# A change to a kernel

A Trainium2 kernel in Tile. Each change is traced through the code before it is run; then its result is given, and at the end why.

## The inputs

From the reference program:

~~~python
D_MODEL = 1024
BATCH = 1
SEQ = 1024
DEPTH = 2
BLOCK = 128
A_HEADS = 8
A_HEAD_DIM = 64
A_WIDTH = A_HEADS * A_HEAD_DIM
DILATED = ((128, 1), (512, 4), (2048, 16))
B_WIDTH = D_MODEL - A_WIDTH
SCONV_WIDTH = 3
IN_SPLITS = (A_WIDTH, A_WIDTH, A_WIDTH, B_WIDTH, B_WIDTH, B_WIDTH)
IN_WIDTH = sum(IN_SPLITS)
RET_HEADS = 4
RET_KDIM = D_MODEL // RET_HEADS
RET_VDIM = 2 * D_MODEL // RET_HEADS
RET_CHUNK = 128
ROPE_BASE = 10000.0
D_FF = 2816
FFN_CONV_WIDTH = 3
EPS = 1e-6
N_EVEN = (DEPTH + 1) // 2
N_ODD = DEPTH // 2
kernel_name = "hybrid_dilated_shortconv_retention_trunk"
_drawn_inputs = setup_inputs
def setup_inputs(seed: int = 0) -> dict:
    key = jax.random.key(seed)
    ks = jax.random.split(key, 24)
    nrm = lambda k, shape, s: jax.random.normal(k, shape, jnp.float32) * s
    gain = lambda k, shape: 1.0 + 0.02 * jax.random.normal(k, shape, jnp.float32)
    D = D_MODEL
    return {
        "x": jax.random.normal(ks[0], (BATCH, SEQ, D), jnp.float32),
        "even_norm": gain(ks[1], (N_EVEN, D)),
        "even_w_in": nrm(ks[2], (N_EVEN, D, IN_WIDTH), D ** -0.5),
        "even_q_gain": gain(ks[3], (N_EVEN, A_HEAD_DIM)),
        "even_k_gain": gain(ks[4], (N_EVEN, A_HEAD_DIM)),
        "even_sconv_w": nrm(ks[5], (N_EVEN, SCONV_WIDTH, B_WIDTH), SCONV_WIDTH ** -0.5),
        "even_w_out": nrm(ks[6], (N_EVEN, A_WIDTH + B_WIDTH, D), (A_WIDTH + B_WIDTH) ** -0.5),
        "odd_norm": gain(ks[7], (N_ODD, D)),
        "ret_wq": nrm(ks[8], (N_ODD, D, RET_HEADS * RET_KDIM), D ** -0.5),
        "ret_wk": nrm(ks[9], (N_ODD, D, RET_HEADS * RET_KDIM), D ** -0.5),
        "ret_wv": nrm(ks[10], (N_ODD, D, RET_HEADS * RET_VDIM), D ** -0.5),
        "ret_wg": nrm(ks[11], (N_ODD, D, RET_HEADS * RET_VDIM), D ** -0.5),
        "ret_gn_gain": gain(ks[12], (N_ODD, RET_HEADS, RET_VDIM)),
        "ret_wo": nrm(ks[13], (N_ODD, RET_HEADS * RET_VDIM, D), (RET_HEADS * RET_VDIM) ** -0.5),
        "ffn_norm": gain(ks[14], (DEPTH, D)),
        "ffn_w_up": nrm(ks[15], (DEPTH, D, 2 * D_FF), D ** -0.5),
        "ffn_conv_w": nrm(ks[16], (DEPTH, FFN_CONV_WIDTH, 2 * D_FF), FFN_CONV_WIDTH ** -0.5),
        "ffn_w_down": nrm(ks[17], (DEPTH, D_FF, D), D_FF ** -0.5),
    }
def setup_inputs(seed=0):
    import zlib
    import numpy as np
    out = dict(_drawn_inputs(seed))
    spreads = {}
    factors = {'even_q_gain': 8.0,
     'even_k_gain': 8.0,
     'odd_norm': 3.258,
     'ret_gn_gain': 6.847,
     'ffn_norm': 2.822}
    for name, (base, spread) in spreads.items():
        noise = np.random.default_rng([zlib.crc32(name.encode()), seed]).standard_normal(out[name].shape)
        drawn = base * np.exp(spread * noise) if base else spread * noise
        out[name] = __import__('jax').numpy.asarray(drawn.astype(out[name].dtype))
    for name, factor in factors.items():
        out[name] = (out[name] * factor).astype(out[name].dtype)
    return out
~~~

## The kernel

This version passes the check below. Parts that the changes do not touch are left out, as marked.

~~~python
from itertools import chain
import numpy as np
import concourse.bass as bass
import concourse.tile as tile
from concourse import mybir
F32 = mybir.dt.float32
F32R = mybir.dt.float32r
AF = mybir.ActivationFunctionType
ALU = mybir.AluOpType
P = 128
T = 1024
D = 1024
NT = T // P
KT = D // P
HALF = 512
DFF = 2816
NFF = DFF // P
AH = 8
EPS = 1e-6
RAW = 5
HL = 7
KH = NFF // 2
AHEAD = 2
LOADS = 4
FILL = (1, 2)
PLAN = "s0 g0 q0 s1 q1 r0 t0 s2 q2 c0 g1 r1 s3 q3 t1 c1 g2 h1 r2 t2 h1 c2 g3 r3 h1 t3 h1 c3 h4"
PLAN_LATE = "d1 t0 d1 c0 r1 d1 t1 d1 c1 d2 q2 h1 r2 d1 t2 d1 q3 h1 c2 r3 h1 t3 h1 c3 h4"
PLAN_DOWN = (
    "a0 d2 a1 d2 a2 d2 a3 d2 A0 d3 b0 b1 B0 A1 B1",
    "d1 t0 d1 c0 d4 t1 c1 d3 h1 d2 b2 A2 B2 b3 h1 t2 c2 h2 A3 B3 t3 c3 h4",
)
SFILL = ((1, 1, 2), (1, 0, 2))
OFILL = ((0, 1, 1, 0), (1, 1, 1, 0))
PAIRS = (((0, 2), (1, 3), (4, 6), (5, 7)), ((0, 4), (1, 5), (2, 6), (3, 7)))
ORDER = tuple(t for p in PAIRS[0] for t in p)
PASSES = ((0, 0), (0, 1), (1, 0))
def _constants():
    ident = np.eye(P, dtype=np.float32)
    delta = np.arange(P)[:, None] - (np.arange(T)[None, :] - (T - P))
    count = np.zeros((P, T), np.int64)
    for window, dil in ((128, 1), (512, 4), (2048, 16)):
        count += (delta >= 0) & (delta % dil == 0) & (delta // dil <= window // dil)
    mask = np.where(count > 0, np.log(np.maximum(count, 1)), -1e30).astype(np.float32)
    tri = np.ones((P, HALF), np.float32)
    tri[:, :P] = np.triu(np.ones((P, P), np.float32))
    half = 128
    inv = np.float32(10000.0) ** (-np.arange(half, dtype=np.float32) / np.float32(half))
    ang = (np.arange(T, dtype=np.float32)[:, None] * inv[None, :]).astype(np.float32).astype(np.float64)
    cos, sin = np.cos(ang).T, np.sin(ang).T
    rot = np.zeros((4, 2, P, 4, HALF), np.float32)
    t = np.arange(T, dtype=np.float64)
    for h in range(4):
        lg = np.log1p(-(2.0 ** (-5.0 - h)))
        dq, dk = np.exp(lg * (t - HALF)), np.exp(lg * (HALF - t)) / 16.0
        for i, tab in enumerate((cos * dq, sin * dq, cos * dk, sin * dk)):
            for s in range(2):
                rot[h, s, :, i, :] = tab[:, s * HALF : (s + 1) * HALF]
    return {"c_ident": ident, "c_mask": mask, "c_tri": tri, "c_rot": rot}
def trunk(tc, a):
    nc = tc.nc
    act, dve, pool, pe, sync = nc.scalar, nc.vector, nc.gpsimd, nc.tensor, nc.sync
    PSUM = bass.MemoryType.PSUM
    uid = [0]
    def nm(s):
        uid[0] += 1
        return f"{s}_{uid[0]}"
    class Pool:
        def __init__(self, name, side="left", space=None):
            kw = {} if space is None else {"space": space}
            if space is None:
                kw["reuse_waits"] = "tile"
            self.cm = tc.tile_pool(name=nm(name), bufs=1, side=side, **kw)
            self.p = self.cm.__enter__()
        def tile(self, shape, tag, bufs=1, dt=F32):
            return self.p.tile(shape, dt, tag=tag, name=nm(tag), bufs=bufs)
        def close(self):
            self.cm.__exit__(None, None, None)
    def psum_pool(name):
        return Pool(name, space=PSUM)
    def f(ap):
        return ap.bitcast(F32)
    def split(hi, lo, src, eng=None):
        act.copy(hi, src)
        (eng or pool).tensor_tensor(lo, src, f(hi), ALU.subtract)
    cp = Pool("cp")
    wp = Pool("wp")
    xp = Pool("xp")
    sm = Pool("sm")
    ident = cp.tile([P, P], "ident")
    mhalf = cp.tile([P, 8], "mhalf")
    cols = cp.tile([P, 30], "cols")
    qgain = cp.tile([P, 1], "qgain")
    xb = xp.tile([P, NT, D], "xb")
    def load(src, n=512):
        raw = wp.tile([P, 512], "raw", RAW)
        sync.dma_start(out=raw if n == 512 else raw.rearrange("p (a n) -> p a n", n=n), in_=src)
        return raw
    def hilo(src, into=None, eng=None):
        hl = wp.tile([P, 2, 512], "hl", HL, F32R) if into is None else into
        split(hl[:, 0, :], hl[:, 1, :], src, eng)
        return hl
    def col_block(w, c0, half):
        return load(w[half * 512 : (half + 1) * 512, c0 : c0 + P].rearrange("(a p) n -> p a n", p=P), P)
    def row_block(w, r, c0):
        return load(w[r * P : (r + 1) * P, c0 : c0 + 512])
    def w_cols(w, c0):
        b = [hilo(col_block(w, c0, i)) for i in range(2)]
        return lambda s, k: b[k // 4][:, s, (k % 4) * P : (k % 4 + 1) * P]
    def w_rows(w, r):
        return [hilo(row_block(w, r, hf * 512)) for hf in range(2)]
    def rsqrt_mean(out, ss, n, width):
        pool.tensor_scalar(out, ss, 1.0 / n, EPS, ALU.mult, ALU.add)
        pool.tensor_tensor(out, out, mhalf[:, :width], ALU.pow)
    def row_gains(g, parts):
        for i, t in enumerate(parts):
            sync.dma_start(out=t, in_=g[0:1, i * HALF : (i + 1) * HALF].to_broadcast([P, HALF]))
        return parts
    def inverse_rms(xt, junk):
        ss = sm.tile([P, 1], "ss", 4)
        act.activation(junk, xt, AF.Square, accum_out=ss)
        r = sm.tile([P, 1], "rr", 8)
        rsqrt_mean(r, ss, D, 1)
        return r
    def normed(xt, r, g, xn):
        for i in range(2):
            cs = slice(i * HALF, (i + 1) * HALF)
            dve.scalar_tensor_tensor(xn[:, cs], xt[:, cs], r, g[i], ALU.mult, ALU.mult)
        return xn
    def turn(xn, h, bank):
        pt = bank()
        for k in range(4):
            pe.transpose(pt[:, k * P : (k + 1) * P], xn[:, (4 * h + k) * P : (4 * h + k + 1) * P], ident)
        return pt.rearrange("p (k t) -> p k t", k=4)
    def combine(n, pts, xc, t12, t34):
        ts = slice(n * P, (n + 1) * P)
        b11, b12, b21, b22 = pts
        t1, t2, t3, t4 = (
            t[:, i * HALF : (i + 1) * HALF].rearrange("p (k t) -> p k t", k=4) for t in (t12, t34) for i in range(2)
        )
        def put(b, src, eng):
            split(xc[b][:, 0, :, ts], xc[b][:, 1, :, ts], src, eng)
        act.copy(t4, b12)
        dve.tensor_tensor(t1, t4, b11, ALU.subtract)
        put(0, b11, dve)
        dve.tensor_tensor(t3, b22, t4, ALU.subtract)
        dve.tensor_tensor(t2, b22, t1, ALU.subtract)
        put(2, b22, dve)
        dve.tensor_tensor(t4, t2, b21, ALU.subtract)
        put(1, b21, dve)
        for b, t in ((3, t1), (5, t3), (4, t2), (6, t4)):
            put(b, t, pool)
    def combine_psum(n, pts, xc, t23, b12):
        ts = slice(n * P, (n + 1) * P)
        p11, p12, p21, p22 = pts
        t2, t3, b12 = (t.rearrange("p (k t) -> p k t", k=4) for t in (t23[:, :HALF], t23[:, HALF:], b12[:, :HALF]))
        def put(b, src, eng=dve):
            split(xc[b][:, 0, :, ts], xc[b][:, 1, :, ts], src, eng)
        act.copy(b12, p12)
        put(0, p11)
        dve.tensor_tensor(t3, p22, b12, ALU.subtract)
        put(5, t3, pool)
        dve.tensor_tensor(t2, t3, p11, ALU.add)
        put(4, t2, pool)
        dve.tensor_tensor(p11, b12, p11, ALU.subtract)
        put(2, p22)
        put(1, p21)
        put(3, p11)
        dve.tensor_tensor(p21, t2, p21, ALU.subtract)
        put(6, p21)
    def strassen(w, c1, c2, xc, fp, banks, out, spare=None, lay=0):
        np_ = len(banks)
        width = HALF // np_
        subs = {11: pool, 12: pool, 22: pool} if np_ == 1 else {}
        def product(u, hl, b, first=True):
            for k in range(4):
                for i, (ws, xs) in enumerate(PASSES):
                    pe.matmul(
                        u, hl[:, ws, k * P : (k + 1) * P], xc[b][:, xs, k, cols_],
                        start=(first and k == 0 and i == 0), stop=(k == 3 and i == 2), skip_group_check=True,
                    )
        def half(u, i):
            if lay:
                return u.rearrange("p (b a t) -> p b a t", a=2, b=2)[:, i, ps_ : ps_ + 2 // np_, :]
            return u.rearrange("p (a b t) -> p a b t", a=2, b=2)[:, ps_ : ps_ + 2 // np_, i, :]
        def v(u):
            return u.rearrange("p (a t) -> p a t", t=256)
        def s_tile():
            return fp.tile([P, 512], "s", 3)
        hl = {}
        def weights(name, src, into=None):
            if name not in hl:
                hl[name] = hilo(src, into, subs.get(name, dve))
        for n, bank in enumerate(banks):
            cols_, ps_ = slice(n * width, (n + 1) * width), n
            if n == 0:
                a11 = col_block(w, c1, 0)
                weights(11, a11)
                a21, a22 = col_block(w, c2, 0), col_block(w, c2, 1)
                s1, s2, s3 = s_tile(), s_tile(), s_tile()
                dve.tensor_tensor(s1, a21, a22, ALU.add)
                dve.tensor_tensor(s2, s1, a11, ALU.subtract)
                dve.tensor_tensor(s3, a11, a21, ALU.subtract)
                a12 = col_block(w, c1, 1)
                weights(12, a12)
                if np_ == 2:
                    yield
                u1, u2 = fp.tile([P, T], "u", 4), fp.tile([P, T], "u", 4)
            x, y, wb, z = (bank()[:, :width] for _ in range(4))
            product(x, hl[11], 0)
            act.copy(half(u1, 0), v(x))
            if n == 0:
                weights(22, a22)
            yield
            product(y, hl[12], 1)
            dve.tensor_tensor(half(u1, 0), half(u1, 0), v(y), ALU.add)
            if n == 0:
                weights("s2", s2)
            yield
            product(wb, hl[22], 6)
            if n == 0:
                weights("s1", s1)
                s4 = s_tile()
                dve.tensor_tensor(s4, a12, s2, ALU.subtract)
            yield
            product(x, hl["s2"], 4, False)
            act.copy(half(u1, 1), v(x))
            if n == 0:
# ... lines 228 to 244 left out
    def sweep(lhs, ws, tiles, bank, after=None):
# ... lines 246 to 260 left out
    def run(gen):
        for _ in gen:
            pass
    xtp = Pool("xtp")
    xT = xtp.tile([P, 2, KT, T], "xT", dt=F32R)
    vp = Pool("vp")
    vf = vp.tile([P, NT, HALF], "vf")
    np_ = Pool("nrm", "right")
    w_in = a["even_w_in"][0]
    def load_x(t):
        sync.dma_start(out=xb[:, t, :], in_=a["x"][0, t * P : (t + 1) * P, :])
    load_x(0)
    sync.dma_start(out=ident, in_=a["c_ident"])
    g0 = row_gains(a["even_norm"][0:1], [np_.tile([P, HALF], f"g{i}") for i in range(2)])
    load_x(1)
    r0 = np_.tile([P, P], "r0")
    sync.dma_start(out=r0[0:12, :], in_=a["even_sconv_w"][0].rearrange("k (j c) -> (k j) c", c=P))
    sync.dma_start(out=r0[12:28, :], in_=a["ret_gn_gain"][0].rearrange("h (j c) -> (h j) c", c=P))
    for i, g in enumerate((a["even_q_gain"], a["even_k_gain"])):
        for j in range(2):
            act.dma_start(out=r0[28 + i : 29 + i, j * 64 : (j + 1) * 64], in_=g)
    for t in range(2, 4):
        load_x(t)
# ... lines 284 to 288 left out
    def sconv(k, j):
        return cols[:, 4 * k + j : 4 * k + j + 1]
    def gncol(h, j):
        return cols[:, 12 + 4 * h + j : 13 + 4 * h + j]
    ps = psum_pool("ps1")
    def n_bank():
        return ps.tile([P, 512], "n", 4)
    def n_rows(t):
        xn = np_.tile([P, D], "xn", 2)
        return normed(xb[:, t, :], inverse_rms(xb[:, t, :], xn), g0, xn)
    xn = n_rows(0)
    for t in range(NT):
# ... lines 301 to 308 left out
    pc = n_bank()
    pe.transpose(pc[:, :30], r0[:30, :], ident[:30, :30])
    dve.tensor_copy(cols, pc[:, :30])
    dve.tensor_scalar(qgain, cols[:, 28:29], cols[:, 29:30], 0.125, ALU.mult, ALU.mult)
    def natural(w, c0, half, banks):
        for k in range(KT):
            hl = early.pop(0) if early else hilo(row_block(w, k, c0))
            for t in range(4):
                t0 = (half * 4 + t) * P
                for i, (xs, ws) in enumerate(PASSES):
                    pe.matmul(
                        banks[t], xT[:, xs, k, t0 : t0 + P], hl[:, ws, :],
                        start=(k == 0 and i == 0), stop=(k == KT - 1 and i == 2),
                    )
    flip = [0]
    def four_banks():
        flip[0] ^= 1
        return [ps.tile([P, 512], "nu"[flip[0]], 4) for _ in range(4)]
    xq = xb.rearrange("p (c two) d -> p c two d", two=2)
    for isk in (1, 0):
        for half in range(2):
            banks = four_banks()
            natural(w_in, 512 * isk, half, banks)
            for t in range(4):
                tt = half * 4 + t
                sq = np_.tile([P, 512], "sq", 2)
                act.activation(sq, banks[t], AF.Square)
                ss = np_.tile([P, AH], "ss8", 4)
                dve.tensor_reduce(ss, sq.rearrange("p (h d) -> p h d", h=AH), mybir.AxisListType.X, ALU.add)
                r = np_.tile([P, AH], "rr8", 4)
# ... lines 339 to 354 left out
    msk = tp.tile([P, T], "msk")
    sync.dma_start(out=msk, in_=a["c_mask"])
    def halves(w, c0):
        hl = w_cols(w, c0)
        for hf in range(2):
            u = ps.tile([P, 512], "u", 2)
            for k in range(KT):
                for i, (ws, xs) in enumerate(PASSES):
                    pe.matmul(
                        u, hl(ws, k), xT[:, xs, k, hf * 512 : (hf + 1) * 512],
                        start=(k == 0 and i == 0), stop=(k == KT - 1 and i == 2),
                    )
                yield None
            yield slice(hf * 512, (hf + 1) * 512), u
    def gated_conv(c):
        z = tp.tile([P, T], "z")
# ... lines 371 to 386 left out
    def bank5():
        return ps.tile([P, 512], "s", 5)
    def softmax(qk, qb, fill):
        prs, mx = {}, {}
        tiles = (2 * qb, 2 * qb + 1)
        for i in tiles:
            prs[i] = [tp.tile([P, T], "p", 6) for _ in range(2)]
            mx[i] = [None, None]
        def parts(k0):
            return [(i, min(512, (i + 1) * P - k0)) for i in tiles]
        def scores(group):
            sp = [bank5() for _ in range(2)]
            c = 0
            for i, k0, n in group:
                for j, (qs, ks) in enumerate(PASSES):
                    for h in range(2):
                        hs = slice(h * 64, h * 64 + 64)
                        pe.matmul(
                            sp[h][:, c : c + n], qk[hs, 0, qs, i * P : (i + 1) * P], qk[hs, 1, ks, k0 : k0 + n],
                            start=(j == 0), stop=(j == 2), skip_group_check=True,
                        )
                c += n
            return sp
        def masked(group, sp):
            c = 0
            for i, k0, n in group:
                for h in range(2):
                    m2 = tp.tile([P, 1], "mx", 8)
                    m0 = T - (i + 1) * P + k0
                    dve.tensor_tensor_reduce(
                        prs[i][h][:, k0 : k0 + n], sp[h][:, c : c + n], msk[:, m0 : m0 + n], 1.0,
                        -3e38 if mx[i][h] is None else mx[i][h], ALU.add, ALU.max, m2,
                    )
                    mx[i][h] = m2
                c += n
# ... lines 422 to 429 left out
        for i in tiles:
            nk = (i + 1) * P
            for h in range(2):
                pr_ = prs[i][h]
                ng = tp.tile([P, 1], "ng", 4)
                dve.tensor_scalar(ng, mx[i][h], -1.0, None, ALU.mult)
                dn = tp.tile([P, 1], "dn", 4)
                act.activation(pr_[:, :nk], pr_[:, :nk], AF.Exp, bias=ng, accum_out=dn)
                rd = tp.tile([P, 1], "rd", 4)
# ... lines 439 to 442 left out
    def weigh(probs, vh, st, head, qb, fill):
        h0 = head * 64
        pv = ps.tile([P, 256], "pv")
        def product(ph, blocks):
            for kb, col, n in blocks:
                for s in range(2):
                    pe.matmul(
                        pv[:, 256 - n :], vh[:, kb, head].rearrange("p s d -> p (s d)"),
                        ph[:, s, col : col + n], start=(kb == 0 and s == 0), stop=(kb == 2 * qb + 1 and s == 1),
                    )
        held = None
        for kg in range(qb + 1):
# ... lines 455 to 462 left out
            ph = tp.tile([P, 2, 512], "ph", 2, dt=F32R)
# ... lines 464 to 471 left out
        tmp = tp.tile([64, 256], "pvt", 2)
        act.copy(tmp, pv[64:128, :])
        dve.tensor_tensor(st[h0 : h0 + 64, qb * 256 : (qb + 1) * 256], pv[0:64, :], tmp, ALU.add)
    def heads(pr, fill):
        qk = tp.tile([P, 2, 2, T], "qk", dt=F32R)
# ... lines 477 to 491 left out
    def values(pr):
        vh = tp.tile([P, NT, 2, 2, 64], "vh", dt=F32R)
        vs = vf[:, :, pr * P : (pr + 1) * P].rearrange("p t (h d) -> p t h d", h=2)
        act.copy(vh[:, :, :, 0, :], vs)
        dve.tensor_tensor(vh[:, :, :, 1, :], vs, f(vh[:, :, :, 0, :]), ALU.subtract)
        return vh
    w_out = a["even_w_out"][0]
    mix = {}
    def gather(js, into, src=None):
        for j in js:
            if j == 4:
                hl = [mix["mp"].tile([P, T], "u", 5, F32R) for _ in range(2)]
            else:
                t = into.tile([P, 2, T], "h" if j == 6 else f"ab{j}", dt=F32R)
                hl = [t[:, s, :] for s in range(2)]
            split(*hl, xb[:, j, :] if src is None else src, dve if j in (1, 5, 0, 6) else None)
            mix[j] = hl
            if src is None:
                load_x(j)
    def project(js, tiles, bank, after=None):
        return sweep(
            [lambda s, t, h=mix[j]: h[s][:, t * P : (t + 1) * P] for j in js],
            [w_rows(w_out, (j // 2) + (4 if j % 2 else 0)) for j in js], tiles, bank, after,
        )
    def u_bank():
        return ps.tile([P, 512], "u", 2)
# ... lines 518 to 533 left out
    def fill(n):
        for _ in range(n):
            next(steps, None)
    units = [(pr, qb) for pr in range(4) for qb in range(4)]
    st3 = tp.tile([P, T], "st3")
    at = {"heads": 1, "values": 1, "pairs": 0}
    qk, vh = heads(0, lambda n: None), values(0)
    held = softmax(qk, 0, lambda n: None)
# ... lines 542 to 566 left out
    def o_bank():
        return ps.tile([P, 512], "o", 4)
    def b_bank():
        return ps.tile([P, 512], "b", 4)
# ... lines 571 to 574 left out
    def open_xc(order=(2, 5, 3, 4, 6, 1, 0)):
        for b in order:
            xcp[b] = Pool("xc", "right")
    def close_xc(*parts):
        for b in parts:
            xcp[b].close()
    def xc_tiles():
        return [xcp[b].tile([P, 2, 4, HALF], "xc", dt=F32R) for b in range(7)]
    open_xc()
    def u_tile():
        return mp.tile([P, T], "u", 5)
    def h_tile():
        return mp.tile([P, 2, T], "h", dt=F32R)
    class Norming:
        def __init__(self, g, lay=0, spread=False):
            self.spread = spread
            self.g = row_gains(g, [wk.tile([P, HALF], "g", 2) for _ in range(2)])
            self.pairs = PAIRS[lay]
            self.r, self.rows, self.pts = {}, {}, {}
        def gain(self, t):
            u = self.rows[t] = u_tile()
            for i in range(2):
                cs = slice(i * HALF, (i + 1) * HALF)
                pool.tensor_tensor(u[:, cs], xb[:, t, cs], self.g[i], ALU.mult)
        def play(self, plan, xc=None, sweep=None, head=None):
            for what, n in plan.split():
                n = int(n)
                if what in "sdh":
                    for _ in range(2 if what == "s" else n):
                        next(head if what == "h" else sweep)
                elif what in "qab":
                    for i in {"q": (0, 1), "a": (0,), "b": (1,)}[what]:
                        t = self.pairs[n][i]
                        self.r[t] = inverse_rms(xb[:, t, :], wk.tile([P, T], "s", 3, mybir.dt.bfloat16))
                elif what == "g":
                    for t in self.pairs[n]:
                        self.gain(t)
                elif what in "rAB":
                    for i in {"r": (0, 1), "A": (0,), "B": (1,)}[what]:
                        t = self.pairs[n][i]
                        if not self.spread:
                            self.rows[t] = normed(xb[:, t, :], self.r[t], self.g, u_tile())
                        elif i:
                            dve.tensor_scalar(self.rows[t], self.rows[t], self.r[t], None, ALU.mult)
                        else:
                            act.mul(self.rows[t], self.rows[t], self.r[t])
                elif what == "t":
                    self.pts[n] = [turn(self.rows[t], h, b_bank) for h in range(2) for t in self.pairs[n]]
                else:
                    (combine_psum if self.spread else combine)(n, self.pts[n], xc, u_tile(), u_tile())
    def first_block(w, c1, c2, xc, lay=0):
        us = []
        def spare():
            return h_tile().rearrange("p s (a n) -> p (s a) n", a=2)[:, :2, :]
        return strassen(w, c1, c2, xc, Both, (o_bank, b_bank), us, spare, lay), us
    class Both:
        @staticmethod
        def tile(shape, tag, bufs):
            return u_tile() if tag == "u" else wk.tile(shape, tag, bufs)
    xc = xc_tiles()
    nrm = Norming(a["ffn_norm"][0:1], spread=True)
    head = first_block(a["ffn_w_up"][0], 0, NFF * P, xc)
    nrm.play(PLAN, xc, project((4, 6), ORDER, o_bank), head[0])
    dp = Pool("dp", space=bass.MemoryType.DRAM)
    hs = dp.tile([NFF, P, T], "hs")
    ts = dp.tile([KH, P, HALF], "ts")
    def down_steps(w):
# ... lines 642 to 644 left out
        def rows(j, k):
            if len(pools) == 1 and k == 3:
                close_xc(6, 4, 3, 5, 2)
                pools.append(Pool("qb"))
            t = pools[-1].tile([P, T], "h", 6 if k < 3 else 2 * KH - 6)
            sync.dma_start(out=t, in_=hs[j * KH + k])
            return t
        def raw():
            return wp.tile([P, HALF], "raw", RAW)
        def rhs(i, j, k):
            return row_block(w, i * KH + k, j * HALF)
        def hl_tile():
            count[0] += 1
            if count[0] % 5 < 3:
                return wp.tile([P, 2, 512], "hl", HL, F32R)
            return mp.tile([P, 2, 512], "u", 5, F32R)
        def both(src, eng=dve):
            return hilo(src, hl_tile(), eng)
        def s_tile():
            return wk.tile([P, HALF], "s", 3)
        def add(o, x, y, op):
            dve.tensor_tensor(o, x, y, op)
            return o
        def load_12(k):
            left[k], right[k] = rows(0, k), rows(1, k)
            return rhs(0, 0, k), rhs(1, 0, k)
        def make_12(k, b11, b21):
            a11, a21, a12, a22 = (t[k][:, i * HALF : (i + 1) * HALF] for t in (left, right) for i in range(2))
            p1 = both(a11), both(b11)
            s1 = kept[k] = pools[k >= 3].tile([P, HALF], "s1", 3 if k < 3 else KH - 3)
            add(s1, a21, a22, ALU.add)
            p2 = both(a12), both(b21)
            add(a21, a11, a21, ALU.subtract)
            return [p1, p2]
        def load_56(k):
            return rhs(0, 0, k), rhs(0, 1, k), rhs(1, 1, k)
        def make_56(k, b11, b12, b22):
            a11, s1 = left[k][:, :HALF], kept[k]
            t1 = add(s_tile(), b12, b11, ALU.subtract)
            p5 = both(s1), both(t1)
            add(s1, s1, a11, ALU.subtract)
            t2 = add(a11, b22, t1, ALU.subtract)
            return [p5, (both(s1), both(t2))]
        def load_37(k):
            return rhs(1, 1, k), rhs(0, 1, k), rhs(1, 0, k)
        def make_37(k, b22, b12, b21):
            a12, s3 = right[k][:, :HALF], left[k][:, HALF:]
            s4 = add(a12, a12, kept[k], ALU.subtract)
            p3 = both(s4), both(b22)
            t3 = add(s_tile(), b22, b12, ALU.subtract)
            p7 = both(s3), both(t3)
            t4 = left[k][:, :HALF]
            add(t4, b21, t4, ALU.subtract)
            act.dma_start(out=ts[k], in_=t4)
            return [p3, p7]
        pair = []
        def quarter(src, k):
            if k % 2 == 0:
                pair.append(wp.tile([P, 2, 512], "hl", HL, F32R))
            hl = pair[-1][:, :, k % 2 * 256 : k % 2 * 256 + 256]
            split(hl[:, 0, :], hl[:, 1, :], src, dve)
            return hl
        def load_4(k):
            return ()
        def make_4(k):
            return [(quarter(right[k][:, HALF : HALF + 256], k), hilo(left[k][:, :HALF], None, dve))]
        def load_4b(k):
            t4, a22 = raw(), raw()
            sync.dma_start(out=t4, in_=ts[k])
            sync.dma_start(out=a22[:, :256], in_=hs[KH + k, :, HALF + 256 : T])
            return t4, a22
        def make_4b(k, t4, a22):
            return [(quarter(a22[:, :256], k), hilo(t4, None, dve))]
        x, y = [o_bank() for _ in range(4)], [b_bank() for _ in range(4)]
        def product(l, r, banks, cols, start, stop):
            for o, c in zip(banks, cols):
                for i, (ls, ws) in enumerate(PASSES):
                    pe.matmul(
                        o, l[:, ls, c * P : (c + 1) * P], r[:, ws, :],
                        start=(start and i == 0), stop=(stop and i == 2), skip_group_check=True,
                    )
        def evict(banks, t0, j):
            for n, o in enumerate(banks):
                c = xb[:, t0 + n, j * HALF : (j + 1) * HALF]
                dve.tensor_tensor(c, c, o, ALU.add)
        four, two = range(4), range(2)
        groups = (
            (load_12, make_12, [(x, four, True), (y, four, True)], [(y, 0, 0), (x, 0, 0)]),
            (load_56, make_56, [(y, four, True), (x, four, False)], [(y, 4, 1), (x, 0, 1)]),
            (load_37, make_37, [(y, four, False), (x, four, False)], [(y, 0, 1), (x, 4, 1)]),
            (load_4, make_4, [(x[:2], two, False)], [(x[:2], 4, 0)]),
# ... lines 736 to 760 left out
    def ffn(l, xc, head, lay, tail):
        w_up, w_down = a["ffn_w_up"][l], a["ffn_w_down"][l]
        cc = wk.tile([P, 132], "cc")
        cw = a["ffn_conv_w"][l].rearrange("k (j c) -> k j c", c=P)
        def conv_columns():
            rows = u_tile()
            sync.dma_start(out=rows[:88, :P], in_=cw[0:2].rearrange("k j c -> (k j) c"))
            sync.dma_start(out=rows[:44, P : 2 * P], in_=cw[2])
            pc = o_bank()
            pe.transpose(pc[:, :88], rows[:88, :P], ident[:88, :88])
            pe.transpose(pc[:, 88:132], rows[:44, P : 2 * P], ident[:44, :44])
            dve.tensor_copy(cc, pc[:, :132])
        def wcol(k, j):
            return cc[:, 44 * k + j : 44 * k + j + 1]
        def conv(j, us):
            cs = u_tile(), u_tile()
            for jj, u, c in ((NFF + j, us[1], cs[1]), (j, us[0], cs[0])):
                act.mul(c, u, wcol(2, jj))
                for d in (1, 2):
                    dve.scalar_tensor_tensor(c[:, d:], u[:, :-d], wcol(2 - d, jj), c[:, d:], ALU.mult, ALU.add)
            act.activation(cs[0], cs[0], AF.Silu)
            dve.tensor_tensor(cs[0], cs[0], cs[1], ALU.mult)
            return cs[0]
        held = []
        def store():
            for j, h in held:
                act.dma_start(out=hs[j], in_=h)
            held.clear()
        done = [0]
        def advance(n):
            for _ in range(n):
                next(d[0])
            done[0] += n
        def until(g):
            advance(LOADS + g * KH - done[0])
# ... lines 796 to 816 left out
    def to_ret(until, down):
        until(3)
        nrm = Norming(a["odd_norm"][0:1], 1)
        nrm.play(PLAN_DOWN[0], sweep=down)
        open_xc((6, 2, 5, 3, 4, 1, 0))
        nxt["xc"] = xc_tiles()
        nxt["head"] = first_block(a["ret_wq"][0], 0, P, nxt["xc"], 1)
        nrm.play(PLAN_DOWN[1], nxt["xc"], down, nxt["head"][0])
    ffn(0, xc, head, 0, to_ret)
    qscr = dp.tile([16, P, 2, 2, HALF], "qscr")
    kscr = dp.tile([4, P, 2, HALF], "kscr")
    scr = dp.tile([16, P, T], "scr")
    vscr = dp.tile([8, P, 2, 4, HALF], "vscr")
    xc = nxt["xc"]
    def values_block(h):
        w = a["ret_wv"][0]
        extra = f(h_tile()).rearrange("p s (a n) -> p (s a) n", a=2)
        def part(i, j, q):
            r, c = j * HALF + q * 256, h * HALF + i * 256
            return load(w[r : r + 256, c : c + 256].rearrange("(a p) n -> p a n", p=P), 256)
        hl = {}
        def weights(name, srcs, eng=dve):
            hl[name] = [hilo(t, None, eng) for t in srcs]
        def banks(kind):
            return [kind() for _ in range(2)]
        def product(u, name, b, first=True):
            for k in range(4):
                for t in range(4):
                    ts, c = slice(t * P, (t + 1) * P), t % 2 * 256
                    for i, (xs, ws) in enumerate(PASSES):
                        pe.matmul(
                            u[t // 2][:, c : c + 256], xc[b][:, xs, k, ts],
                            hl[name][k // 2][:, ws, k % 2 * 256 : k % 2 * 256 + 256],
                            start=(first and k == 0 and i == 0 and t % 2 == 0), stop=(k == 3 and i == 2),
                            skip_group_check=True,
                        )
        def copy(u, bs):
            for i, o in enumerate(bs):
                act.copy(u[:, i * HALF : (i + 1) * HALF], o)
        def add(u, bs, op=ALU.add):
            for i, o in enumerate(bs):
                c = u[:, i * HALF : (i + 1) * HALF]
                dve.tensor_tensor(c, c, o, op)
        def put(u, i, half):
            hi = u_tile().bitcast(F32R)
            for n in range(2):
                c = slice(n * HALF, (n + 1) * HALF)
                act.copy(hi[:, c], u[:, c])
                dve.tensor_tensor(u[:, c].bitcast(F32R), u[:, c], f(hi[:, c]), ALU.subtract)
            for n, t in enumerate((f(hi), u)):
                act.dma_start(
                    out=vscr[2 * h + half, :, n, :, i * 256 : (i + 1) * 256], in_=t.rearrange("p (t c) -> p t c", t=4)
                )
        s1, s2, s3 = ([wk.tile([P, HALF], "s", 3), extra[:, n, :]] for n in range(3))
# ... lines 871 to 908 left out
        yield
        product(z, "s4", 2, False)
        add(u12, z)
        put(u12, 0, 1)
        weights("22", [part(1, 1, q) for q in range(2)], pool)
        yield
        wb = banks(o_bank)
        product(wb, "22", 6)
        add(u21, wb, ALU.subtract)
        put(u21, 1, 0)
        yield
    def rotated(h, s, us):
        for half in range(2):
            tab = u_tile().rearrange("p (a t) -> p a t", a=2)
            sync.dma_start(out=tab, in_=a["c_rot"][h, half, :, 2 * s : 2 * s + 2, :])
            cs, sn = tab[:, 0, :], tab[:, 1, :]
            u0, u1 = (u[:, half * HALF : (half + 1) * HALF] for u in us)
            hl = h_tile().rearrange("p s (a t) -> p s a t", a=2)
            for i, (x, y) in enumerate(((u0, cs), (u1, sn), (u0, sn), (u1, cs))):
                dve.tensor_tensor(f(hl[:, i // 2, i % 2]), x, y, ALU.mult)
            dve.tensor_tensor(u0, f(hl[:, 0, 0]), f(hl[:, 0, 1]), ALU.subtract)
            dve.tensor_tensor(u1, f(hl[:, 1, 0]), f(hl[:, 1, 1]), ALU.add)
            for i, u in enumerate((u0, u1)):
                split(hl[:, 0, i], hl[:, 1, i], u, dve)
                if s == 1 and half == 0:
                    act.dma_start(out=kscr[h, :, i], in_=u)
            act.dma_start(out=qscr[4 * h + 2 * half + s], in_=f(hl))
    rt = {}
    wo = a["ret_wo"][0]
    def fetch_q(h, half):
        q = rt[0].tile([P, 2, 2, HALF], "q", 2, dt=F32R)
        sync.dma_start(out=f(q), in_=qscr[4 * h + 2 * half])
        return q
    def fetch_k(h, half):
        k, kf = rt[1].tile([P, 2, 2, HALF], "k", dt=F32R), None
        sync.dma_start(out=f(k), in_=qscr[4 * h + 2 * half + 1])
        if half == 0:
            kf = rt[1].tile([P, 2, HALF], "kf")
            sync.dma_start(out=kf, in_=kscr[h])
        return k, kf
    SOFF = (0, 512, 896, 1152)
    def scores(q, k):
        sT = rt[3].tile([P, 2, 1280], "sT", dt=F32R)
        for j in range(4):
            n = HALF - j * P
            b = b_bank()
            for d in range(2):
                for i, (ks, qs) in enumerate(PASSES):
                    pe.matmul(
                        b[:, :n], k[:, ks, d, j * P : (j + 1) * P], q[:, qs, d, j * P :],
                        start=(d == 0 and i == 0), stop=(d == 1 and i == 2),
                    )
            t = wk.tile([P, HALF], "s", 3)
            dve.tensor_tensor(t[:, :n], b[:, :n], unit0["tri"][:, :n], ALU.mult)
            split(sT[:, 0, SOFF[j] : SOFF[j] + n], sT[:, 1, SOFF[j] : SOFF[j] + n], t[:, :n], (pool, dve)[j % 2])
        return sT
    def key_rows(kf):
        kn = rt[3].tile([P, 4, HALF], "ky", dt=F32R).rearrange("p t (s d) -> p t s d", s=2)
        for t in range(4):
            pt = b_bank()
            for d in range(2):
                pe.transpose(pt[:, d * P : (d + 1) * P], kf[:, d, t * P : (t + 1) * P], ident)
            act.copy(kn[:, t, 0, :], pt[:, :256])
            dve.tensor_tensor(kn[:, t, 1, :], pt[:, :256], f(kn[:, t, 0, :]), ALU.subtract)
        return kn
    def first_state(kn, v):
        pd = [o_bank(), o_bank()]
        for t in range(4):
            for d in range(2):
                for i, (ks, vs) in enumerate(PASSES):
                    pe.matmul(
                        pd[d], kn[:, t, ks, d * P : (d + 1) * P], v[:, vs, t, :],
                        start=(t == 0 and i == 0), stop=(t == 3 and i == 2),
                    )
        st = rt[3].tile([P, 2, 2, HALF], "st", dt=F32R)
        for d in range(2):
            act.copy(st[:, 0, d, :], pd[d])
            dve.tensor_tensor(st[:, 1, d, :], pd[d], f(st[:, 0, d, :]), ALU.subtract)
        return st
    def outputs(half, q, v, sT, st):
        y = f(rt[3].tile([P, 4, HALF], "ky", dt=F32R))
        held = []
        def scale(t, o, mv, r):
            dve.tensor_scalar(y[:, t, :], o, mv[:, 0:1], r, ALU.subtract, ALU.mult)
        for t in range(4):
            o = b_bank()
            terms = [(sT[:, :, SOFF[j] + (t - j) * P : SOFF[j] + (t - j + 1) * P], v[:, :, j, :]) for j in range(t + 1)]
            if half:
                terms += [(q[:, :, d, t * P : (t + 1) * P], st[:, :, d, :]) for d in range(2)]
            for n, (l, r) in enumerate(terms):
                for i, (ls, rs) in enumerate(PASSES):
                    pe.matmul(
                        o, l[:, ls, :], r[:, rs, :], start=(n == 0 and i == 0), stop=(n == len(terms) - 1 and i == 2)
                    )
            bs, mv, r = rt[3].tile([P, 6], "bs", 3), rt[3].tile([P, 2], "mv", 3), sm.tile([P, 1], "rr", 8)
            dve.bn_stats(bs, o)
            dve.bn_aggr(mv, bs)
            rsqrt_mean(r, mv[:, 1:2], 1, 1)
            held.append((t, o, mv, r))
            fill(OFILL[half][t])
            if t:
                scale(*held.pop(0))
        return y, lambda: scale(*held.pop(0))
    def gated(h, y, gt, last):
        if last:
            t = h_tile()
            yT = [t[:, :, i * HALF : (i + 1) * HALF] for i in range(2)]
            yT += [u_tile().bitcast(F32R).rearrange("p (s t) -> p s t", s=2) for _ in range(2)]
        else:
            t = [yp.tile([P, 2, 2, HALF], f"y{i}", dt=F32R) for i in range(2)]
            yT = [t[c // 2][:, :, c % 2] for c in range(4)]
        for c in range(4):
            pt = b_bank()
            for t in range(4):
                pe.transpose(pt[:, t * P : (t + 1) * P], y[:, t, c * P : (c + 1) * P], ident)
            dve.scalar_tensor_tensor(gt[:, c, :], pt, gncol(h, c), gt[:, c, :], ALU.mult, ALU.mult)
            split(yT[c][:, 0], yT[c][:, 1], gt[:, c, :], (pool, dve)[c % 2])
        return yT
    def wo_sweep(half, h, yT, g, tiles, after=None):
        def lhs(j):
            return lambda s, t: yT[2 * g + j][:, s, (t - 4 * half) * P : (t - 4 * half + 1) * P]
        return sweep(
            [lhs(j) for j in range(2)], [w_rows(wo, h * 4 + 2 * g + j) for j in range(2)], tiles, o_bank, after
        )
    def fetch_v(h, half, queue=act):
        v = rt[4 if half else 2].tile([P, 2, 4, HALF], "v", dt=F32R)
        for s in range(2):
            queue.dma_start(out=f(v[:, s]), in_=vscr[2 * h + half, :, s])
        return v
    def fetch_g(h, half):
        t, ts = rt[3].tile([P, 4, HALF], "gt"), slice(half * HALF, (half + 1) * HALF)
        sync.dma_start(out=t, in_=scr[4 * h : 4 * h + 4, :, ts].rearrange("a p t -> p a t"))
        return t
    unit0 = {}
    def last_block(steps):
        yield next(steps)
        close_xc(0)
        rt[0] = Pool("rt0")
        unit0["q"] = fetch_q(0, 0)
        unit0["tri"] = wk.tile([P, HALF], "g", 2)
        sync.dma_start(out=unit0["tri"], in_=a["c_tri"])
        yield next(steps)
        close_xc(1)
        rt[1] = Pool("rt1")
        unit0["k"] = fetch_k(0, 0)
        yield next(steps)
        close_xc(4)
        rt[2] = Pool("rt2")
        unit0["v"] = fetch_v(0, 0, sync)
        yield from steps
        close_xc(3, 5, 2, 6)
        rt[3] = Pool("rt3")
        rt[4] = Pool("rt4")
    blocks = [((("ret_wq", 0), b_bank), (("ret_wg", 0), o_bank), (("ret_wk", 0), b_bank), (("ret_wg", 2), o_bank), None)] * 4
    for h in range(4):
        for n, block in enumerate(blocks[h]):
            if block is None:
                run(last_block(values_block(h)) if h == 3 else values_block(h))
                continue
            (name, i), kind = block
            c0 = (h * (4 if name == "ret_wg" else 2) + i) * P
            us = []
            steps = strassen(a[name][0], c0, c0 + P, xc, Both, (kind,), us, lay=1)
            if h == n == 0:
                steps, us = nxt["head"]
            run(steps)
            if name != "ret_wg":
                rotated(h, int(name == "ret_wk"), us)
                continue
            for j, u in enumerate(us):
                act.activation(u, u, AF.Silu)
                act.dma_start(out=scr[4 * h + i + j], in_=u)
    yp = Pool("yp")
    units = [(h, half) for h in range(4) for half in range(2)]
    q, (k, kf) = unit0["q"], unit0["k"]
    v, gt = unit0["v"], fetch_g(0, 0)
    steps = iter(())
    for n, (h, half) in enumerate(units):
        more = n + 1 < len(units)
        sT = scores(q, k)
        fill(SFILL[half][0])
        if half == 0:
            kn = key_rows(kf)
            fill(SFILL[half][1])
            st = first_state(kn, v)
        if more:
            q2, (k, kf) = fetch_q(*units[n + 1]), fetch_k(*units[n + 1])
        y, finish = outputs(half, q, v, sT, st)
        if more:
            q = q2
            fill(SFILL[half][2])
            v = fetch_v(*units[n + 1])
        finish()
        if more:
            run(steps)
        else:
            fill(2)
        yT = gated(h, y, gt, not more)
        if not more:
            run(steps)
            nrm = Norming(a["ffn_norm"][1:2])
            nrm.play("q0 r0 q1")
        if more:
            gt = fetch_g(*units[n + 1])
            tiles = range(4 * half, 4 * half + 4)
            steps = chain(*[wo_sweep(half, h, yT, g, tiles) for g in range(2)])
    for p in (yp, rt[4], rt[3], rt[2], rt[1], rt[0]):
        p.close()
    open_xc()
    xc = xc_tiles()
    head = first_block(a["ffn_w_up"][1], 0, NFF * P, xc)
    nrm.play(PLAN_LATE, xc, chain(*[wo_sweep(half, h, yT, g, ORDER[4:]) for g in range(2)]), head[0])
    def to_out(until, down):
        def put(t, cs=slice(0, D)):
            sync.dma_start(out=a["out"][0, t * P : (t + 1) * P, cs], in_=xb[:, t, cs])
        until(3)
        next(down)
        next(down)
        for t in range(4):
            put(t)
            next(down)
        for t in (6, 7):
            put(t, slice(HALF, D))
        for _ in range(5):
            next(down)
        next(down)
        next(down)
        for t in (4, 5):
            put(t)
        run(down)
        for t in (6, 7):
            put(t, slice(0, HALF))
    ffn(1, xc, head, 0, to_out)
    for p in (ps, dp, wk, mp, sm, xp, wp, cp):
        p.close()
_INS = [
    "x", "even_norm", "even_w_in", "even_q_gain", "even_k_gain", "even_sconv_w", "even_w_out",
    "odd_norm", "ret_wq", "ret_wk", "ret_wv", "ret_wg", "ret_gn_gain", "ret_wo",
    "ffn_norm", "ffn_w_up", "ffn_conv_w", "ffn_w_down",
]
def kernel(**inputs):
    import concourse.bacc as bacc
    from concourse.bass_utils import run_bass_kernel_spmd
    nc = bacc.Bacc("TRN2", target_bir_lowering=False, num_devices=1, dynamic_dma_scratch_size=1024)
    arrays, aps = {}, {}
    for name, v in [(n, inputs[n]) for n in _INS] + list(_constants().items()):
        v = np.ascontiguousarray(v)
        arrays[f"in_{name}"] = v
        aps[name] = nc.dram_tensor(f"in_{name}", v.shape, mybir.dt.from_np(v.dtype), kind="ExternalInput").ap()
    aps["out"] = nc.dram_tensor("out_0", (1, T, D), F32, kind="ExternalOutput").ap()
    with tile.TileContext(nc) as tc:
        trunk(tc, aps)
    r = run_bass_kernel_spmd(nc, [arrays], core_ids=[0])
    return r.results[0]["out_0"]
~~~

## The check

Each version is built for the chip and then run in the instruction-level simulator with its race detector on. The run must end, and the outputs must be finite and agree with the reference within bounds. A version can fail by a data race, a semaphore race, a deadlock, NaN or inf, wrong values, a read of memory that it has not written, or a refusal by the build. The simulator fills memory that was never written with NaN and refuses most reads of bytes that still belong to an earlier tile. Tile gives a tile its slot at its first write; tiles of one tag take their slots in the order in which the code first writes them, while other ready work may be reordered; a deadlock over slots is found when the kernel is built.

## Change 1, to the kernel above

~~~diff
--- before.py
+++ after.py
@@ -24,7 +24,7 @@
 LOADS = 4
 FILL = (1, 2)
 PLAN = "s0 g0 q0 s1 q1 r0 t0 s2 q2 c0 g1 r1 s3 q3 t1 c1 g2 h1 r2 t2 h1 c2 g3 r3 h1 t3 h1 c3 h4"
-PLAN_LATE = "d1 t0 d1 c0 r1 d1 t1 d1 c1 d2 q2 h1 r2 d1 t2 d1 q3 h1 c2 r3 h1 t3 h1 c3 h4"
+PLAN_LATE = "d1 t0 d1 c0 g1 r1 d1 t1 d1 c1 d2 g2 q2 h1 r2 d1 t2 d1 q3 h1 c2 g3 r3 h1 t3 h1 c3 h4"
 PLAN_DOWN = (
     "a0 d2 a1 d2 a2 d2 a3 d2 A0 d3 b0 b1 B0 A1 B1",
     "d1 t0 d1 c0 d4 t1 c1 d3 h1 d2 b2 A2 B2 b3 h1 t2 c2 h2 A3 B3 t3 c3 h4",
@@ -1106,8 +1106,8 @@
         yT = gated(h, y, gt, not more)
         if not more:
             run(steps)
-            nrm = Norming(a["ffn_norm"][1:2])
-            nrm.play("q0 r0 q1")
+            nrm = Norming(a["ffn_norm"][1:2], spread=True)
+            nrm.play("g0 q0 r0 q1")
         if more:
             gt = fetch_g(*units[n + 1])
             tiles = range(4 * half, 4 * half + 4)
~~~

### Trace

1. Hunks in order.
- Hunk 1: `PLAN_LATE` gains `g1` before `r1`, `g2` before `q2`, and `g3` before `r3`. These touch the `u` tag of `mp` (5 slots), `xb`, and the gain tiles.
- Hunk 2: the last `Norming` gets `spread=True` and its first play becomes `g0 q0 r0 q1`. This changes the `r` branch (in-place scaling) and selects `combine_psum`, which writes `b_bank` PSUM tiles.

2. Is each row tile written before it is scaled? `gain` does `u = self.rows[t] = u_tile()` and writes both 512-column halves. With `spread`, `r` only scales `self.rows[t]` in place. With `PAIRS[0]`, g0 covers tiles 0,2, g1 1,3, g2 4,6 and g3 5,7; r0 to r3 use the same pairs, each after its g. `self.r[t]` comes from q0 and q1 in the first play and from q2 and q3 later, each ahead of its r. No row is read unwritten and no key is missing.

3. Could a gain read `xb` before the residual is added? The remaining sweep covers `ORDER[4:]` = 4,6,5,7. Tiles 0 to 3 belong to unit (3,0), whose sweep is drained by `run(steps)` before `Norming` is built, so g0 and g1 read final rows. g2 sits after `d1 d1 d1 d1 d2`, six sweep steps, with no d between it and `q2`, which reads the same rows 4 and 6. g3 follows all eight d steps and also `q3`. The body of `sweep` is left out, but the gains read no earlier, in sweep steps, than the sums of squares for the same rows, and q2 and q3 have not moved relative to the d steps.

4. Does the order of `u` first writes change? Before: yT two (in `gated`, last), r0 two, c0 two, r1 two, c1 two, r2 two, u1 and u2 at the second h step, c2 two, r3 two, c3 two. Now the g positions take the r entries. Only g2 and g0 move past other items: g0 past q0, which takes two `s` tiles and `sm` tiles, and g2 past `q2 h1`. That h1 is the first `next` of `strassen`; with `np_ == 2` it reaches `yield` before the line allocating u1 and u2. The sequence of `u` tiles is therefore unchanged.

5. Can the five slots lock? yT holds two through the sweep, leaving three. g0 takes two, c0 takes the third plus one freed by the transposes of t0. g1 needs the other freed row slot and one of c0's tiles. c0's pool splits precede g1 in code and do not wait for it, so they finish. The same holds for g2 after c1. At the second h step t2 has been issued, so rows 4 and 6 can drop. u1 and u2 outlive c2: the three other slots serve c2 and g3, provided yT has gone after the eight d steps, a demand equal to the former plan's. c3 gets one slot plus those freed by t3. No cycle appears.

6. Are `combine_psum` operands legal? `pts` is ordered t0h0, t1h0, t0h1, t1h1, matching p11, p12, p21, p22. Each vector subtraction or addition has one PSUM input: p22 with b12, t3 with p11, b12 with p11, t2 with p21. The Trainium skill's PSUM page permits one PSUM tensor input for VectorE and 4-byte writes, and says GpSimd cannot reach PSUM. Pool splits get only `t3` and `t2`, in SBUF, and the two PSUM overwrites are by `dve` in float32. `gain` on pool reads only SBUF.

7. Do the overwrites destroy values still needed? `put(0, p11)` and `t2 = t3 + p11` come before `p11 = b12 - p11`; `put(1, p21)` precedes `p21 = t2 - p21`. Tile orders these accesses by tile history. Results: slot 3 is b12-b11, slot 5 b22-b12, slot 4 b22-b12+b11, slot 6 that minus b21. These equal `combine`.

8. Values: x·g·r replaces x·r·g, a rounding difference. `act.mul` with a per-partition scale is an ordinary ScalarE affine operand.

9. Do banks or gain tiles change lifetime? t takes four `b` banks; c releases them before the next t. Between t3 and c3 there is one h1, a step on the `o_bank` half. The `g` tiles are allocated at the same point, next to `tri`, and their last reader is now g3 instead of r3.

10. Forecast: no fault found. The riskiest access is g2's read of `xb` rows 4 and 6 during the sweep; `d2 g2 q2` places it beside the existing read of those rows. Remaining doubt lies in the left-out sweep and strassen lines.

Verdict before the run: it passes the check (chance of passing: 93 in 100).

### Result

The version passed the check. It also gave the right result on a Trainium2 chip.

## Why change 1 passed

A near version deadlocked:

~~~text
DeadlockException: Deadlock detected!
Tile u_3271_18015 (needed by I-18020, InstTensorTensor from kernel.py::160) is waiting for a slot of tag 'u' of pool 'mp_988' (bufs=5); all of that tag's slots are held by u_3205_17781, u_3206_17782, u_3267_17993, u_3268_17996, u_3272_18016.
Tile b_3276_18059 (needed by I-18060, InstMatmult from kernel.py::132) is waiting for a slot of tag 'b' of pool 'ps3_1048' (bufs=4); all of that tag's slots are held by b_3263_17973, b_3265_17983, b_3266_17988, b_3275_18054.
[cut]
~~~

From that version to this one:

~~~diff
--- before.py
+++ after.py
@@ -25,5 +25,5 @@
 FILL = (1, 2)
 PLAN = "s0 g0 q0 s1 q1 r0 t0 s2 q2 c0 g1 r1 s3 q3 t1 c1 g2 h1 r2 t2 h1 c2 g3 r3 h1 t3 h1 c3 h4"
-PLAN_LATE = "d1 t0 g1 d1 c0 r1 d1 t1 d1 c1 g2 d2 q2 h1 r2 g3 d1 t2 d1 q3 h1 c2 r3 h1 t3 h1 c3 h4"
+PLAN_LATE = "d1 t0 d1 c0 g1 r1 d1 t1 d1 c1 d2 g2 q2 h1 r2 d1 t2 d1 q3 h1 c2 g3 r3 h1 t3 h1 c3 h4"
 PLAN_DOWN = (
     "a0 d2 a1 d2 a2 d2 a3 d2 A0 d3 b0 b1 B0 A1 B1",
~~~

The weakest place is the five-slot `u` tag of `mp` at `c0`. Two slots stay with `yT` until the sweep ends, so three remain for the rows and for the two tiles of `combine_psum`. Here `c0` stands before `g1`: its first-written tile `b12` takes the fifth slot, and its second takes a slot freed by the transposes of `t0`. `g1` then takes the other freed row slot and one that `c0` releases.

The near version wrote `t0 g1 d1 c0`. `g1` takes the fifth slot and one freed row slot, leaving one for `c0`. The message fits: `u_3205`, `u_3206` are likely `yT`, `u_3267`, `u_3268` the `g1` rows, `u_3272` is `b12`, and `u_3271` is the tile that `t3` needs. The `g1` rows are freed only by `t1`, whose second bank `b_3276` waits for banks that `t0` filled and `c0` must still read. So `t1` waits for `c0`, and `c0` waits for `t1` or for the sweep to free `yT`. The rule comes from the code and the message: five slots, first writes in code order.

`g3` also stood before `c2` there, but the shown message does not reach it and the count differs: once the eight sweep steps have freed `yT`, only `u1` of the `strassen` pair has been written before `c2`, so the `g3` rows, `u1` and the two tiles of `c2` come to five. The passing plan puts `g3` after `c2`.

The trace in hindsight. Step 5 decided it: "c0 takes the third plus one freed by the transposes of t0", then `g1` after. Recounted, that is two for `yT`, two rows and one free, which matches the five slots. It left unsaid that `b` banks make `t1` wait for `c0`, which is one part of the loop in the near version; step 9 held the bank half. Steps 4 and 5 are false about `u2`: they count it among the first writes at the second `h` step and give it a slot at `c2`, but that step only calls for the tile and writes `u1`. The first four `strassen` steps, all that the plan runs before `c3`, never write `u2`, and a slot is given at the first write. The error overstates the demand, so the verdict stands. Steps 3 and 5 leaned on the left-out `sweep`, and step 5 on the left-out end of `strassen`; the build and run settle those slot doubts for this order. The chip run also settles the doubt over the values of step 7 for these inputs.

To carry over. When a plan moves a tile's first write earlier, count that tag's slots at each consumer in code order, including the long-held ones, and check whether the early tiles are freed only by work waiting on that consumer's PSUM banks.
